# Hybrid layer: SSD, RG-LRU, attention and a convolutional gated FFN

A Trainium2 kernel in Tile, and a series of changes to it. Each change is traced through the code, then its result is given.

The kernel handles the sequence in four chunks of 512 tokens, the last one with 16 further tokens and 8 sample columns, so that its width `WL` is 536. Python generators for projection, attention, `ssd` and the small tail are passed to `mingle`, and each `yield` lets another stream add its instructions. In the projections and the FFN, TensorE multiplies fp32 values as `hi`/`lo` pairs summed in PSUM, while the vector, scalar and gpsimd engines evacuate, convolve and gate. Intermediate results such as `xbd`, `cts` and `mixT` go to DRAM and are read back by a later stage. Every tile belongs to a tag with a fixed number of slots, and the data dependencies together with slot reuse order the engines.

## The inputs

The reference program's inputs, by name, type and shape:

~~~text
x_prompt: float32 [1, 2048, 1024]
x_sample: float32 [8, 1, 1024]
cache_k: float32 [1, 160, 128, 6, 64]
cache_v: float32 [1, 160, 128, 6, 64]
page_table: int32 [8, 16]
state_ssm: float32 [1, 8, 6, 64, 128]
state_ssm_conv: float32 [1, 8, 3, 896]
state_rg: float32 [1, 8, 256]
state_rg_conv: float32 [1, 8, 3, 256]
state_ffn_conv: float32 [1, 8, 2, 2816]
meta_tokens: float32 [16, 1024]
norm1: float32 [1, 1024]
w_in: float32 [1, 1024, 2950]
ssd_conv_w: float32 [1, 4, 896]
ssd_conv_b: float32 [1, 896]
ssd_dt_bias: float32 [1, 6]
ssd_a_log: float32 [1, 6]
ssd_d: float32 [1, 6]
ssd_norm: float32 [1, 384]
q_norm: float32 [1, 64]
k_norm: float32 [1, 64]
sb_bias: float32 [1, 6]
sb_out_norm: float32 [1, 384]
rg_conv_w: float32 [1, 4, 256]
rg_conv_b: float32 [1, 256]
rg_wa: float32 [1, 4, 64, 64]
rg_ba: float32 [1, 4, 64]
rg_wx: float32 [1, 4, 64, 64]
rg_bx: float32 [1, 4, 64]
rg_lambda: float32 [1, 256]
rg_out_norm: float32 [1, 256]
w_out: float32 [1, 1024, 1024]
norm2: float32 [1, 1024]
w_up: float32 [1, 1024, 5632]
ffn_conv_w: float32 [1, 3, 2816]
ffn_conv_b: float32 [1, 2816]
w_down: float32 [1, 2816, 1024]
~~~

## The kernel

This version passes the check below. Parts that the changes do not touch are left out, as marked.

~~~python
from contextlib import ExitStack
import concourse.bass as bass
import concourse.tile as tile
from concourse import mybir
from concourse.bass import ds
from concourse.masks import make_identity
F32 = mybir.dt.float32
F32R = mybir.dt.float32r
I32 = mybir.dt.int32
BF16 = mybir.dt.bfloat16
AF = mybir.ActivationFunctionType
ALU = mybir.AluOpType
AX = mybir.AxisListType
PSUM = bass.MemoryType.PSUM
DRAM = bass.MemoryType.DRAM
D = 1024
NK = 8
T = 2064
NMETA = 16
NQ = 4
CH = 512
TAIL = 16
SOFF = 32
SMALL = 40
SCOL = CH + TAIL
WL = SCOL + 8
H = 6
HD = 64
NF = 22
EPS = 1e-6
NPAGE = 16
PACK = 2 * NK + 16 + 4 * H + 512 + 7 * 5 + 2 * 5 + NF * 4
C_ERF = 0.044715
C_TANH = 0.7978845608028654
def build(tc, a, o):
    nc = tc.nc
    ctx = ExitStack()
    with ctx:
        cp = ctx.enter_context(tc.tile_pool(name="cp", bufs=1))
        wp = ctx.enter_context(tc.tile_pool(name="wp", bufs=1))
        tp = ctx.enter_context(tc.tile_pool(name="tp", bufs=1))
        pm = ctx.enter_context(tc.tile_pool(name="pm", bufs=1, space=PSUM))
        dp = ctx.enter_context(tc.tile_pool(name="dp", bufs=1, space=DRAM))
        N = dict(
            t=6, xk=3, rb=2, hl=2, sz=6, R=2, ah_=3, al_=2, b4=3, su=5, lq=3, lk=2, lv=2, pg=3, pu=3, msm=8, ssm=10, dsm=11, mr=2, sr=4,
            dr=4, pr=2, ah=3, w=7, mm=3, mp=1, z=1, tr=1, acc=1, sd=1,
        )
        cur = ["m"]
        done = set()
        st = {}
        P = {}
        cnt = [0]
        def mk(pool, shape, dt, tag, bufs):
            cnt[0] += 1
            t = pool.tile(list(shape), dt, tag=tag, name=f"{tag}_{cnt[0]}", bufs=bufs)
            return t
        def const(shape, dt, tag):
            return mk(cp, shape, dt, tag, 1)
        def ps(tag):
            return mk(pm, [128, 512], F32, tag, N[tag])
        def mps():
            st["mps"] = i = st.get("mps", -1) + 1
            if "late" in st:
                return ps(("mm", "z", "mm", "sd", "mm", "tr", "mp", "acc")[i % 8])
            return ps("mp" if i % 4 == 3 and "fp" not in done else "mm")
        def two(a_, b_, free):
            st[a_] = 1 - st.get(a_, 1)
            return ps(b_ if st[a_] and free in done else a_)
        def zps():
            return two("z", "sd", ("ssd", 3))
        def trps():
            return two("tr", "mp", "fp")
        def tmp(tag="t"):
            return mk(tp, [128, WL + 3], F32, tag, N[tag])
        def hl():
            return mk(P["ph"], [128, WL], F32R, "hl", N["hl"])
        def sd(tag, dt=F32):
            if cur[0] == "p":
                return mk(P["ph"], [128, 516], dt, "pu", N["pu"])
            if cur[0] == "d":
                return mk(P["ap"], [128, 384], dt, "su", N["su"])
            return mk(P["ap"], [128, 516 if tag == "R" else 512], dt, tag, N[tag])
        def sm():
            k = cur[0] + "sm"
            return mk(tp, [128, 32], F32, k, N[k])
        def sr(n=30):
            k = cur[0] + "r"
            return mk(tp, [128, n], F32, f"{k}{n}", N[k] * (2 if n == 30 else 1))
        def ld(tag):
            return mk(P["ap"], [128, 512], F32R, tag, N[tag])
        def pg():
            return mk(P["ph"], [128, 384], F32, "pg", N["pg"])
        def b3(shape, dt=F32):
            return mk(P["ap"], shape, dt, "b4", N["b4"])
# ... lines 95 to 104 left out
        def dram(shape, tag):
            return mk(dp, shape, F32, tag, 1)
        def rows(t):
            return 128 if t < 4 else SMALL
        def ntok(c):
            return CH if c < 3 else WL
        def ntile(c):
            return 4 if c < 3 else 5
# ... lines 113 to 124 left out
        ysd = [dram([CH, 384], f"ysd{c}") for c in range(NQ)]
        def pieces(c):
            return [(0, CH)] if c < 3 else [(0, WL // 2), (WL // 2, WL // 2)]
        def rounded(hi, x, pool=False):
# ... lines 129 to 171 left out
            def quarter(name, n, q):
                return part(name, q, shape=(128, 2, n))
# ... lines 174 to 202 left out
        def wbuf(dt):
            return mk(wp, [128, 1024], dt, "w", N["w"])
        def fetch():
            nx = next(order, None)
            if nx is None:
                return
            key, src, shape = nx
            n = shape[1] * shape[2]
            if key[0] == "seven":
                _, i, f, nm = key
                if nm == "a11":
                    for x in ((i, f), (1 - i, f + 2 * i)):
                        if x[1] < NF and ("raw", *x) not in st:
                            st["raw", *x] = [mk(P["lp"], [128, 1024], F32, "raw", 4) for _ in range(2)]
                            for j, t in enumerate(st["raw", *x]):
                                nc.sync.dma_start(t, a["w_up"][x[0]][x[1] + j])
                two_ = None
                if nm[0] == "a":
                    t = wbuf(F32R)
                    two_ = [t[:, :512], t[:, 512:]]
                    c0 = 0 if nm == "a11" else 512
                    for j, t in enumerate(two_):
                        nc.sync.dma_start(t.bitcast(F32), kept["w_up", i, f + (nm == "a22")][j][:, c0:c0 + 512])
                raws.append((None, two_, key, shape, n))
            elif key[0] == "w_down4":
                two_ = [wbuf(F32R) for _ in range(2)]
                for j, t in enumerate(two_):
                    for i in range(2):
                        w = kept["w_down", key[1] + i, key[2] // 2][j].rearrange("p (f c) -> p f c", f=2)
                        c0 = key[2] % 2 * 256
                        nc.sync.dma_start(t[:, i * 512:(i + 1) * 512].rearrange("p (f c) -> p f c", f=2).bitcast(F32), w[:, :, c0:c0 + 256])
                raws.append((None, two_, key, shape, n))
            elif key in kept:
                two_ = [wbuf(F32R) for _ in range(2)]
                for j, t in enumerate(two_):
                    nc.sync.dma_start(t[:, :n].bitcast(F32), kept[key][j])
                raws.append((None, two_, key, shape, n))
            else:
                raw = wbuf(F32)
                nc.sync.dma_start(raw[:, :n], src)
                raws.append((raw, None, key, shape, n))
        def sums(i, f, nm):
            r0, r1 = st["raw", i, f]
            s_ = st["sums", i, f] = st.get(("sums", i, f), {})
            def new(k, x, y, op):
                s_[k] = mk(P["ph"], [128, 516], F32, "pu", N["pu"])[:, :512]
                nc.gpsimd.tensor_tensor(s_[k], x, y, op)
# ... lines 250 to 260 left out
            return hi, lo
        def split_part():
            if raws:
                raw, two_, key, shape, n = raws.pop(0)
                if key[0] == "seven" and two_ is None:
                    two_ = sums(*key[1:])
                if two_ is None:
                    two_ = hi, lo = wbuf(F32R), wbuf(F32R)
                    st["nw"] = nw = st.get("nw", 0) + 1
                    far = key[0] in ("w_out", "w_up", "w_down")
                    rounded(hi[:, :n], raw[:, :n], nw > 2 and not far)
                    (nc.gpsimd if far else nc.vector).tensor_tensor(lo[:, :n], raw[:, :n], hi[:, :n].bitcast(F32), ALU.subtract)
                    kept[key] = dram([2, 128, n], "ws" + "_".join(map(str, key)))
                    for j, t in enumerate(two_):
                        nc.sync.dma_start(kept[key][j], t[:, :n].bitcast(F32))
                parts.append([t[:, :n].rearrange("p (k c) -> p k c", k=shape[1]) for t in two_])
                fetch()
        def wpart():
            while len(parts) < 2 and raws:
                split_part()
            return parts.pop(0)
# ... lines 282 to 302 left out
        def spread(rs, c):
# ... lines 304 to 315 left out
            return rb
        def split(hi, lo, x):
            rounded(hi, x)
            nc.vector.tensor_tensor(lo, x, hi.bitcast(F32), ALU.subtract)
        def split_gain(hi, lo, x, g):
            r = nc.scalar.activation(hi, x, AF.Copy, scale=g)
            nc.vector.scalar_tensor_tensor(lo, x, g, hi.bitcast(F32), ALU.mult, ALU.subtract)
            return r
# ... lines 324 to 327 left out
        def rms_rows(x, r, n):
            sq = sd("R").bitcast(BF16)
            ss = sr(1)
            nc.scalar.activation(sq[:r, :n], x, AF.Square, accum_out=ss[:r])
            return rstd(ss[:r], 1, n)
# ... lines 333 to 381 left out
        def softplus_into(out, x, r, n, sign=1.0):
            l = log1p_exp_neg_abs(x, r, n)
            m = sm()
            nc.vector.tensor_scalar(m[:r, :n], x, sign, 0.0, ALU.mult, ALU.max)
            nc.vector.tensor_tensor(out, m[:r, :n], l[:r, :n], ALU.add)
# ... lines 387 to 390 left out
            nc.sync.dma_start(v, a[name])
            return v, w
        def samp_out(dst, v, w, taps):
            nc.sync.dma_start(dst[:, :, 0:taps - 2, :], v[:, :, 1:taps - 1, :])
            nc.sync.dma_start(dst[:, :, taps - 2, :], w)
        def conv(outs, c, wts, j, hs, taps, samp, nsamp, rb=None, buf=None):
            W = ntok(c)
            nt = CH if c < 3 else CH + TAIL
            nh = taps - 1
            buf = tmp() if buf is None else buf
            acc = tmp()
            nc.scalar.copy(buf[:, 0:nh], hs[:, j, :])
            for p, c0, n in outs:
                evac(buf[:, nh + c0:nh + c0 + n], p[:, :n], None if rb is None else rb[:, c0:c0 + n])
                if rb is None:
                    nc.scalar.activation(acc[:, c0:c0 + n], p[:, :n], AF.Identity,
                                         bias=wts[:, j, taps:taps + 1], scale=wts[:, j, taps - 1:taps])
            if rb is not None:
                nc.scalar.activation(acc[:, :W], buf[:, nh:nh + W], AF.Identity,
                                     bias=wts[:, j, taps:taps + 1], scale=wts[:, j, taps - 1:taps])
            for q in range(nh):
                nc.vector.scalar_tensor_tensor(acc[:, :nt], buf[:, q:q + nt], wts[:, j, q:q + 1], acc[:, :nt],
                                               ALU.mult, ALU.add)
            nc.scalar.copy(hs[:, j, :], buf[:, nt:nt + nh])
            if c == 3:
                for q in range(nh):
                    nc.vector.scalar_tensor_tensor(acc[:, SCOL:SCOL + 8], samp[:, j, q, :], wts[:, j, q:q + 1],
                                                   acc[:, SCOL:SCOL + 8], ALU.mult, ALU.add)
                nc.scalar.copy(nsamp[:, j, :], buf[:, nh + SCOL:nh + SCOL + 8])
            return acc
        def norm1(c):
            W = ntok(c)
            hx = new_hx(None if c % 2 else P["ph"])
            st[c, "hx"] = hx
            if c == 0:
                xs = [tmp() if k < 7 else tmp("xk") for k in range(NK)]
                for k, x in enumerate(xs):
                    x_load(x, c, k)
                    if k in (0, 7):
                        fetch()
                for k, x in enumerate(xs):
                    st["x0"] = split_gain(hx[0][:, k, :W], hx[1][:, k, :W], x[:, :W], g1[:, k:k + 1])
                    if k == 1:
                        split_part()
                    yield 0.1
                st["xs"] = xs
                return
            ss = sr(10)
            for t in range(ntile(c)):
                r = rows(t)
                for i in range(2):
                    x = tmp("xk")
                    cs = slice(i * 512, i * 512 + 512)
                    nc.sync.dma_start(x[:r, :512], a["xp"][c * CH + t * 128:c * CH + t * 128 + 128, cs] if t < 4 else a["xs40"][:, cs])
                    with tc.issue_after(st["x0"].ins) if c == 1 else ExitStack():
                        nc.scalar.activation(x[:r, :512], x[:r, :512], AF.Square, accum_out=ss[:r, 2 * t + i:2 * t + i + 1])
                yield 0.0
            sv = ss[:, :10].rearrange("p (t i) -> p t i", i=2)
            s1 = sr(5)
            nc.vector.tensor_tensor(s1[:, 0:4], sv[:, 0:4, 0], sv[:, 0:4, 1], ALU.add)
            rs = [rstd(s1[:, 0:4], 4, D)]
            if c == 3:
                nc.vector.tensor_tensor(s1[:SMALL, 4:5], sv[:SMALL, 4:5, 0], sv[:SMALL, 4:5, 1], ALU.add)
                rs.append(rstd(s1[:SMALL, 4:5], 1, D))
            rb = spread(rs, c)
            for k in range(NK):
                x = tmp("xk")
                x_load(x, c, k)
                scaled(x, x, g1[:, k:k + 1], rb, W)
                split(hx[0][:, k, :W], hx[1][:, k, :W], x[:, :W])
                yield 0.1
        def norm_late(c):
            W, xs = ntok(c), st["xs"]
            sq = tmp("rb")
            for k, x in enumerate(xs):
                s2 = sq if k == 0 else tmp("xk")
                st["x0"] = nc.scalar.activation(s2[:, :W], x[:, :W], AF.Square)
                if k:
# ... lines 469 to 475 left out
        def scaled(out, x, g, rb, W):
            nc.vector.scalar_tensor_tensor(out[:, :W], x[:, :W], g, rb[:, :W], ALU.mult, ALU.mult)
        def inproj(c):
            hx = st[c, "hx"]
            W = ntok(c)
# ... lines 481 to 527 left out
            def out_z(t, p):
                r = rows(t)
                s = tmp()
                rs = 1.0 if rb is None else rsn[:, t:t + 1]
                nc.scalar.activation(s[:r, :384], p[:r, :384], AF.Sigmoid, scale=rs)
                nc.vector.scalar_tensor_tensor(st[c, "dtr"][:r, t, :], p[:r, 384:390], rs, dtb[:r], ALU.mult, ALU.add)
# ... lines 534 to 549 left out
            for j in range(7):
                w = wpart()
                outs = lin_T(w, hx, c)
                acc = conv(outs, c, cw, j, hist, 4, scv, nscv, rb)
                s = tmp()
                nc.scalar.activation(s[:, :W], acc[:, :W], AF.Sigmoid)
                nc.vector.tensor_tensor(s[:, :W], acc[:, :W], s[:, :W], ALU.mult)
                nc.sync.dma_start(xbd[c][j], s[:, :W])
                yield 5.2
                yield next(few, 0.0)
                if c == 3 and j == 3:
                    yield from post_v(ts, c)
                if j == 0:
                    st["rgl"]()
                    yield 2.0
                if j == 1:
                    yield from rglru_out(c)
                for _ in range(3):
                    yield next(nxt, 0.0)
            if c == 3:
                samp_out(o["sconvs"], scv, nscv, 4)
                nc.sync.dma_start(o["nsconv"], hist)
            done.add(("in", c))
        def none(*_):
            yield 0.0
        def squares(qc, b, c, r3):
            if not r3:
                r3.append(mk(P["ph"], [128, 3, WL], F32, "r3", 1))
            nc.scalar.activation(r3[0][:, b, :ntok(c)], qc[:, :ntok(c)], AF.Square)
        def sums_qk(qc, b, c, r3):
            W = ntok(c)
            r3 = r3[0]
            sq = r3[:, b, :]
            for c0, n in pieces(c):
                p = mps()
                nc.tensor.matmul(p[:, :n], pair, sq[:, c0:c0 + n], start=True, stop=True)
                st["sum"] = nc.scalar.activation(r3[:, b, c0:c0 + n], p[:, :n], AF.Identity, scale=1.0 / HD, bias=eps)
            yield 0.9
        def post_qk(qcs, c, which, r3):
            W = ntok(c)
            r3 = r3[0]
            with tc.issue_after(st["sum"].ins):
                nc.scalar.preload_act_table_set("natural_log_exp_and_others")
            nc.scalar.activation(r3[:, :, :W], r3[:, :, :W], AF.Ln)
            nc.scalar.activation(r3[:, :, :W], r3[:, :, :W], AF.Exp, scale=-0.5)
            for b, qc in enumerate(qcs):
                scaled(qc, qc, gq if which == "q" else gk, r3[:, b, :], W)
                hi, lo = r3[:, b, :].bitcast(F32R), hl()
                split(hi[:, :W], lo[:, :W], qc[:, :W])
                for j, v in enumerate((hi, lo)):
                    nc.sync.dma_start((qts if which == "q" else kts)[c][j, :, b, :], v[:, :CH].bitcast(F32))
                    if c == 3:
# ... lines 602 to 631 left out
        def rglru(hx, c):
            W = ntok(c)
# ... lines 634 to 676 left out
        def rglru_gates(xc, j, c, srg, nsrg, gr, sq):
            W = ntok(c)
# ... lines 679 to 713 left out
        def rglru_out(c):
            W = ntok(c)
            yT = st["yT"]
            sq = [mk(P["ph"], [128, WL], F32R, "hl", N["hl"]).bitcast(F32) for j in range(2)]
            for j in range(2):
                nc.scalar.activation(sq[j][:, :W], yT[j][:, :W], AF.Square)
            rb = rms_T(sq, c, ones, 256)
            for j in range(2):
                scaled(yT[j], yT[j], grg[:, j:j + 1], rb, W)
                nc.sync.dma_start(mixT[c][:, 6 + j, :], yT[j][:, :W])
            yield 1.0
        def mix_store(y, r, c, t, b0, g):
            p = ps("sd" if cur[0] == "d" else "tr")
            for b in range(3):
                nc.tensor.transpose(p[:, b * 128:b * 128 + r], y[:r, b * 128:(b + 1) * 128], ident[:r, :r])
            m = sd("al_")
            mv = m[:, :384].rearrange("p (b t) -> p b t", b=3)[:, :, :r]
            nc.vector.tensor_tensor(mv, p[:, :384].rearrange("p (b t) -> p b t", b=3)[:, :, :r],
                                    g[:, :, None].to_broadcast([128, 3, r]), ALU.mult)
            for c0, r0, n in ((t * 128, 0, 128),) if t < 4 else ((CH, 0, TAIL), (SCOL, SOFF, 8)):
                nc.sync.dma_start(mixT[c][:, b0:b0 + 3, c0:c0 + n], mv[:, :, r0:r0 + n])
        def ssd(c):
            W = ntok(c)
            nt_ = ntile(c)
            dtr, zs = st[c, "dtr"], st[c, "zs"]
            n = nt_ * H
            dt = mk(cp, [128, 5, H], F32, "dt", 1)
            dta = mk(cp, [128, 5, H], F32, "dta", 1)
            softplus_into(dt[:, :nt_, :].rearrange("p t h -> p (t h)"), dtr[:, :nt_, :].rearrange("p t h -> p (t h)"),
                          128, n)
            nc.vector.tensor_tensor(dta[:, :nt_, :], dt[:, :nt_, :], av[:, None, :].to_broadcast([128, nt_, H]), ALU.mult)
            yield 3.0
            for t in range(nt_):
                r = 128 if t < 4 else TAIL
                p = ps("sd")
                with tc.issue_after(st["pe"].ins):
                    nc.tensor.matmul(p[:H, :r], dta[:r, t, :], umask[:r, :r], start=True, stop=True)
                ct = sd("")
                nc.vector.tensor_copy(ct[:H, :r], p[:H, :r])
                nc.sync.dma_start(cts[c][t, :, :r], ct[:H, :r])
            yield 1.0
            for t in range(nt_):
                r = 128 if t < 4 else TAIL
                s0 = t * 128
                xbc = b3([128, 7, 128])
                if t == 4:
                    nc.vector.memset(xbc[:, :, TAIL:SOFF], 0.0)
                for c0, r0, n in ((s0, 0, 128),) if t < 4 else ((CH, 0, TAIL), (SCOL, SOFF, 8)):
                    nc.sync.dma_start(xbc[:, :, r0:r0 + n], xbd[c][:, :, c0:c0 + n].rearrange("j p t -> p j t"))
                sl = slice(0, r)
                cc = sm()
                p1 = ps("sd")
                nc.tensor.matmul(p1[:r, 0:H], umask[:r, :r], dta[:r, t, :], start=True, stop=True)
                nc.vector.tensor_copy(cc[:r, :H], p1[:r, 0:H])
                E = b3([128, 780])
# ... lines 769 to 782 left out
                ecum = E[:r, 768:774]
                px = ps("sd")
                for b in range(3):
                    nc.tensor.transpose(px[:r, b * 128:(b + 1) * 128], xbc[:, b, sl], ident)
                pxv = px[:r, :384].rearrange("p (h d) -> p h d", h=H)
                xdt = sd("sz")
                xdv = xdt[:r, :384].rearrange("p (h d) -> p h d", h=H)
                nc.vector.tensor_tensor(xdv, pxv, dt[:r, t, :, None].to_broadcast([r, H, HD]), ALU.mult)
                xD = sd("sz")
                xDv = xD[:r, :384].rearrange("p (h d) -> p h d", h=H)
                nc.vector.tensor_tensor(xDv, pxv, dv[:r, :, None].to_broadcast([r, H, HD]), ALU.mult)
                xe = sd("al_")
                xev = xe[:r, :384].rearrange("p (h d) -> p h d", h=H)
                nc.gpsimd.tensor_tensor(xev, xdv, Ev[:, :, r - 1:r].to_broadcast([r, H, HD]), ALU.mult)
                pb = ps("sd")
                for b in range(2):
                    nc.tensor.transpose(pb[:r, b * 128:(b + 1) * 128], xbc[:, 3 + b, sl], ident)
                bn = sd("ah_")
                nc.scalar.copy(bn[:r, :256], pb[:r, :256])
                pc = ps("sd")
                for g in range(2):
                    nc.tensor.matmul(pc[:r, g * 128:g * 128 + r], xbc[:, 3 + g, sl], xbc[:, 5 + g, sl], start=True, stop=True)
                cb = sd("R")
                cbv = cb[:r, :256].rearrange("p (g t) -> p g t", g=2)[:, :, :r]
                nc.vector.tensor_tensor(cbv, pc[:r, :256].rearrange("p (g t) -> p g t", g=2)[:, :, :r],
                                        umask[:r, None, :r].to_broadcast([r, 2, r]), ALU.mult)
                w = b3([128, H, 128])
                for g in range(2):
                    nc.vector.tensor_tensor(w[:r, g * 3:g * 3 + 3, :r], Ev[:, g * 3:g * 3 + 3, :],
                                            cbv[:, g:g + 1, :].to_broadcast([r, 3, r]), ALU.mult)
                yield 2.0
                hst = sst["h"]
                pi = ps("sd")
                for g in range(2):
                    nc.tensor.matmul(pi[:r, g * 192:(g + 1) * 192], xbc[:, 5 + g, sl], hst[:, g * 192:(g + 1) * 192],
                                     start=True, stop=True)
                y = sd("sz")
                if t == 4:
                    nc.vector.memset(y[:SMALL, :384], 0.0)
                yv = y[:r, :384].rearrange("p (h d) -> p h d", h=H)
                nc.vector.tensor_tensor(yv, pi[:r, :384].rearrange("p (h d) -> p h d", h=H),
                                        ecum[:, :, None].to_broadcast([r, H, HD]), ALU.mult)
                py = ps("sd")
                for h in range(H):
                    nc.tensor.matmul(py[:r, h * 64:(h + 1) * 64], w[:r, h, :r], xdt[:r, h * 64:(h + 1) * 64],
                                     start=True, stop=True)
                nc.vector.tensor_tensor(y[:r, :384], y[:r, :384], py[:r, :384], ALU.add)
                pst = ps("sd")
                for g in range(2):
                    nc.tensor.matmul(pst[:, g * 192:(g + 1) * 192], bn[:r, g * 128:(g + 1) * 128],
                                     xe[:r, g * 192:(g + 1) * 192], start=True, stop=True)
                hn = mk(cp, [128, 384], F32, "hst", 2)
                nc.vector.tensor_tensor(hn.rearrange("p (h d) -> p h d", h=H), hst.rearrange("p (h d) -> p h d", h=H),
                                        E[:, 774:780, None].to_broadcast([128, H, HD]), ALU.mult)
                nc.vector.tensor_tensor(hn, hn, pst[:, :384], ALU.add)
                sst["h"] = hn
                nc.gpsimd.tensor_tensor(y[:r, :384], y[:r, :384], xD[:r, :384], ALU.add)
                if t == 4:
                    nc.sync.dma_start(o["nssm"], hn)
                    yield from ssd_sample(y, xbc, dt, dta)
                    r = SMALL
                zt = sd("al_")
                nc.sync.dma_start(zt[:r, :384], zs[t][:r])
                nc.vector.tensor_tensor(y[:r, :384], y[:r, :384], zt[:r, :384], ALU.mult)
                rs = rms_rows(y[:r, :384], r, 384)
                nc.scalar.activation(y[:r, :384], y[:r, :384], AF.Copy, scale=rs)
                mix_store(y, r, c, t, 0, gssd)
                yield 2.0
        def ssd_sample(y, xbc, dt, dta):
            sl = slice(SOFF, SOFF + 8)
            pick = ident[0:SMALL, SOFF:SMALL]
            pd = ps("sd")
            for q, src in enumerate((dt, dta)):
                for b in range(3):
                    e = sd("R")[:, :128]
                    nc.vector.tensor_copy(e[:SMALL].rearrange("p (j d) -> p j d", j=2),
                                          src[:SMALL, 4, 2 * b:2 * b + 2, None].to_broadcast([SMALL, 2, HD]))
                    nc.tensor.matmul(pd[:, (q * 3 + b) * 8:(q * 3 + b) * 8 + 8], e[:SMALL], pick, start=True, stop=True)
            dts = mk(tp, [128, 3, 8], F32, "dts", 1)
            eas = mk(tp, [128, 3, 8], F32, "eas", 1)
            nc.vector.tensor_tensor(dts, pd[:, 0:24].rearrange("p (b s) -> p b s", b=3), xbc[:, 0:3, sl], ALU.mult)
            nc.scalar.activation(eas, pd[:, 24:48].rearrange("p (b s) -> p b s", b=3), AF.Exp)
            ys = mk(tp, [128, 3, SMALL], F32, "ysT", 1)
            nc.vector.memset(ys, 0.0)
            p = ps("sd")
            for j in range(4):
                nc.tensor.transpose(p[:8, j * 128:(j + 1) * 128], xbc[:, 3 + j, sl], ident)
            bc = b3([128, 780])
            nc.vector.tensor_copy(bc[:8, :512], p[:8, :512])
            bv = bc[:8, :512].rearrange("s (k g n) -> s k g n", k=2, g=2)
            for half in range(2):
                for b in range(3):
                    nc.sync.dma_start(bcd[:, half, :, b, :], bv[:, :, (b + half) // 2, :])
            yield 1.0
            for s in range(8):
                hs = sd("sz")[:, :384].rearrange("p (b n) -> p b n", b=3)
                nc.sync.dma_start(hs, a["s_ssm"][:, s])
                hn = sd("ah_")[:, :384].rearrange("p (b n) -> p b n", b=3)
                pr = sd("al_")[:, :384].rearrange("p (b n) -> p b n", b=3)
                bc = b3([128, 780])
                for half in range(2):
                    nc.sync.dma_start(bc[half * 64:(half + 1) * 64, :768], bcd[s, half].rearrange("k b n -> (k b n)").partition_broadcast(64))
                for k in range(2):
                    pv = bc[:, k * 384:(k + 1) * 384].rearrange("p (b n) -> p b n", b=3)
                    if k == 0:
                        nc.vector.tensor_tensor(hn, pv, dts[:, :, s:s + 1].to_broadcast([128, 3, 128]), ALU.mult)
                        nc.gpsimd.tensor_tensor(hs, hs, eas[:, :, s:s + 1].to_broadcast([128, 3, 128]), ALU.mult)
                        nc.vector.tensor_tensor(hn, hn, hs, ALU.add)
                        nc.sync.dma_start(o["ssms"][:, s], hn)
                    else:
                        nc.vector.tensor_tensor(pr, hn, pv, ALU.mult)
                nc.vector.tensor_reduce(ys[:, :, SOFF + s:SOFF + s + 1], pr, axis=AX.X, op=ALU.add)
                yield 2.0
            p = ps("sd")
            for b in range(3):
                nc.tensor.transpose(p[:SMALL, b * 128:(b + 1) * 128], ys[:, b, :], ident)
            nc.vector.tensor_copy(y[SOFF:SMALL, :384], p[SOFF:SMALL, :384])
            px = ps("sd")
            for b in range(3):
                nc.tensor.transpose(px[:SMALL, b * 128:(b + 1) * 128], xbc[:, b, 0:SMALL], ident)
            xD = sd("al_")
            nc.vector.tensor_tensor(xD[SOFF:SMALL, :384].rearrange("p (h d) -> p h d", h=H),
                                    px[SOFF:SMALL, :384].rearrange("p (h d) -> p h d", h=H),
                                    dv[SOFF:SMALL, :, None].to_broadcast([8, H, HD]), ALU.mult)
            nc.vector.tensor_tensor(y[SOFF:SMALL, :384], y[SOFF:SMALL, :384], xD[SOFF:SMALL, :384], ALU.add)
# ... lines 908 to 917 left out
        def stick(ps, rr, nk, bias, nbias, carry, mask):
            sz = sd("sz")
            R = sd("R")
# ... lines 921 to 1050 left out
        def attention_tail():
# ... lines 1052 to 1070 left out
            R_ = 96
# ... lines 1072 to 1115 left out
        def attention_sample():
# ... lines 1117 to 1127 left out
            def page_load(dst, src, i):
# ... lines 1129 to 1133 left out
                tc.add_manual_dep(issued[-1].ins, st["pe"].ins.name,
# ... lines 1135 to 1185 left out
        def outproj(c):
            W = ntok(c)
# ... lines 1188 to 1215 left out
            for k in range(NK):
                if late:
                    split_gain(hx[0][:, k, :W], hx[1][:, k, :W], xs[k][:, :W], g2[:, k:k + 1])
                else:
                    x = tmp("xk")
                    scaled(x, xs[k], g2[:, k:k + 1], rb, W)
                    split(hx[0][:, k, :W], hx[1][:, k, :W], x[:, :W])
            st[c, "rb2"] = rms_T([sq, s2], c, ones, D) if late else None
            yield 1.0
            st[c, "x2"] = xs
            st[c, "h2"] = hx
        def ffn(c):
            W = ntok(c)
            hx, xs, rb = st[c, "h2"], st[c, "x2"], st[c, "rb2"]
            sfv, nsfv = samp_state("s_ffn_conv", NF, 3) if c == 3 else (None, None)
            def gate(g):
                s = tmp()
                nc.scalar.activation(s[:, :W], g[:, :W], AF.Sigmoid)
                nc.vector.tensor_tensor(g[:, :W], g[:, :W], s[:, :W], ALU.mult)
                if rb is not None:
                    nc.gpsimd.tensor_tensor(g[:, :W], g[:, :W], rb[:, :W], ALU.mult)
                return g
            def token_sums():
                for n in range(4):
                    st["tt", n] = [mk(P["lp"], [128, 4, HW_], F32R, f"tt{n}{j}", 1) for j in range(2)]
                A, B = slice(0, HW_), slice(HW_, W)
                for k in range(4):
                    x = [tmp() for _ in range(2)]
                    for j in range(2):
                        nc.scalar.activation(x[j][:, :W], xs[k + 4 * j][:, :W], AF.Copy, scale=g2[:, k + 4 * j:k + 4 * j + 1])
                    t = []
                    t23 = mk(P["lp"], [128, WL], F32R, "a5", 2).bitcast(F32)
                    for n in range(4):
                        t.append(pg()[:, :HW_] if n < 2 else t23[:, (n - 2) * HW_:(n - 1) * HW_])
                        p, q = ((x[0][:, B], x[0][:, A]), (x[1][:, B], t[0]), (x[1][:, B], x[0][:, B]), (x[1][:, A], t[min(n, 1)]))[n]
                        nc.gpsimd.tensor_tensor(t[n], p, q, ALU.subtract)
                        hi, lo = [z[:, k, :] for z in st["tt", n]]
                        rounded(hi, t[n])
                        nc.vector.tensor_tensor(lo, t[n], hi.bitcast(F32), ALU.subtract)
            def seven(f, i, out):
                A, B = slice(0, HW_), slice(HW_, W)
                banks = [mps()[:, :HW_] for _ in range(3)]
                def x(k0, s):
                    return [h[:, k0:k0 + 4, s] for h in hx]
                def prod(b, xx, first=False):
                    wh, wl = wpart()
                    for k in range(4):
                        for j, (w_, h_) in enumerate(((wh, xx[0]), (wh, xx[1]), (wl, xx[0]))):
                            nc.tensor.matmul(banks[b], w_[:, k, :], h_[:, k, :], start=first and k == 0 and j == 0, stop=k == 3 and j == 2,
                                             skip_group_check=True)
                def add(o_, p, q):
                    nc.vector.tensor_tensor(o_, p, q, ALU.add)
                prod(0, x(0, A), True)
                p1 = mk(P["lp"], [128, HW_], F32, "p1", 2)
                nc.scalar.copy(p1, banks[0])
                yield 1.4
                prod(1, st["tt", 1], True)
                v = pg()[:, :HW_]
                add(v, banks[1], p1)
                yield 1.4
                prod(2, st["tt", 0], True)
                yield 1.4
                prod(0, x(4, A))
                nc.scalar.copy(out[0][:, A], banks[0])
                yield 1.4
                prod(1, st["tt", 2])
                u = pg()[:, :HW_]
                add(u, banks[1], p1)
                add(out[1][:, B], banks[2], u)
# ... lines 1285 to 1291 left out
            def finish(f, g, u):
                hi, lo = act(f)
                nc.vector.tensor_tensor(g[:, :W], g[:, :W], u, ALU.mult)
                rounded(hi[:, :W], g[:, :W])
                nc.vector.tensor_tensor(lo[:, :W], g[:, :W], hi[:, :W].bitcast(F32), ALU.subtract)
                acts[f] = hi, lo
            def up(f):
                wg = wpart()
# ... lines 1300 to 1303 left out
                ou = lin_T(wu, hx, c)
                hi, lo = act(f)
                for p, c0, n in ou:
                    s_ = slice(c0, c0 + n)
                    nc.vector.tensor_tensor(g[:, s_], g[:, s_], p[:, :n], ALU.mult)
                rounded(hi[:, :W], g[:, :W])
                nc.vector.tensor_tensor(lo[:, :W], g[:, :W], hi[:, :W].bitcast(F32), ALU.subtract)
                yield 5.2
                up.out = (hi, lo)
            def act(f):
                tag = "ah" if c == 0 or f % 5 < 3 else "xk" if f % 5 == 3 else "b4"
                if tag == "ah":
                    return [mk(P["ph"], [128, WL], F32R, t, N["ah"]) for t in ("ah", "al")]
                if tag == "xk":
                    return [mk(tp, [128, WL + 3], F32R, tag, N[tag])[:, :WL] for _ in range(2)]
                if c < 3:
                    return [mk(tp, [128, WL + 3], F32R, "rb", N["rb"])[:, :WL] for _ in range(2)]
                return [mk(P["lp"], [128, WL], F32R, "a5", 2) for _ in range(2)]
            def down(g, i):
                wh, wl = wpart()
                nd = NK // len(g)
                if c == 3 and i == 0 and len(g) == 4:
                    cells = [(d, c0, n, mps()) for d in range(nd) for c0, n in pieces(c)]
                    for xx in ((0, 1), (2, 3)):
                        for d, c0, n, p in cells:
                            for x in xx:
                                hi, lo = acts[g[x]]
                                for j, (w_, x_) in enumerate(((wh, hi), (wh, lo), (wl, hi))):
                                    nc.tensor.matmul(p[:, :n], w_[:, x, d * 128:d * 128 + 128], x_[:, c0:c0 + n], start=(x == 0 and j == 0),
                                                     stop=(x == 3 and j == 2))
                    for d, c0, n, p in cells:
                        nc.vector.tensor_tensor(xs[d][:, c0:c0 + n], xs[d][:, c0:c0 + n], p[:, :n], ALU.add)
                    yield 0.65 * len(g) * nd
                    return
                for d in range(i * nd, (i + 1) * nd):
                    ds_ = slice((d - i * nd) * 128, (d - i * nd) * 128 + 128)
                    for c0, n in pieces(c):
                        s_ = slice(c0, c0 + n)
                        p = mps()
                        for x, f in enumerate(g):
                            hi, lo = acts[f]
                            for j, (w_, x_) in enumerate(((wh, hi), (wh, lo), (wl, hi))):
                                nc.tensor.matmul(p[:, :n], w_[:, x, ds_], x_[:, s_], start=(x == 0 and j == 0),
                                                 stop=(x == len(g) - 1 and j == 2))
                        nc.vector.tensor_tensor(xs[d][:, s_], xs[d][:, s_], p[:, :n], ALU.add)
                    yield 0.65 * len(g)
            acts, ups = {}, {}
            HW_ = W // 2
            if c == 3:
                token_sums()
            for kind, f, i in ffn_plan(c):
                if kind == "seven" and i == 0:
                    bufs = [tmp() for _ in range(2)]
                    yield from seven(f, i, [b[:, 2:2 + W] for b in bufs])
                    for j, b in enumerate(bufs):
                        nc.gpsimd.tensor_tensor(b[:, 2:2 + W], b[:, 2:2 + W], rb[:, :W], ALU.mult)
                        ups[f + j] = gate(conv((), c, fw, f + j, fhist, 3, sfv, nsfv, rb, b))
                    continue
                if kind == "seven":
                    uc = [mk(P["lp"], [128, WL], F32, "uc", 2)[:, :W] for _ in range(2)]
                    yield from seven(f, i, uc)
                    continue
# ... lines 1366 to 1387 left out
        def chain(*gens):
            for g in gens:
                yield from g
        def wait(*keys):
            for k in keys:
                while k not in done:
                    yield None
# ... lines 1395 to 1416 left out
        def then(g, *keys):
            yield from g
            done.update(keys)
        side = ExitStack()
        P["ap"] = side.enter_context(tc.tile_pool(name="ap", bufs=1, side="right"))
        early = ExitStack()
        P["ph"] = early.enter_context(tc.tile_pool(name="hp", bufs=1))
        def switch():
            early.close()
            P["ph"] = ctx.enter_context(tc.tile_pool(name="fp", bufs=1))
# ... lines 1427 to 1431 left out
        def switch_late():
            side.close()
            P["lp"] = ctx.enter_context(tc.tile_pool(name="lp", bufs=1, side="right"))
# ... lines 1435 to 1497 left out
        mingle((
# ... lines 1499 to 1501 left out
            ("s", chain(*(chain(wait(("in", c)), then(attention(c), ("att", c))) for c in range(3)),
                        wait("fp"), then(attention_tail(), "tail"), then(attention(3), ("att", 3))),
             lambda: 3.45 if "fp" in done else 4.7),
            ("d", chain(*(chain(wait(("in", c)), then(ssd(c), ("ssd", c))) for c in range(NQ))), 7.5),
            ("p", chain(wait("fp", ("ffn", 0)), then(small(), "small")), 10.0),
        ))
_FLAT = ("w_inT", "w_zdt", "w_v", "w_out", "w_up", "w_down")
_OUTS = {
# ... lines 1510 to 1513 left out
def layout(inp):
# ... lines 1515 to 1525 left out
    def col(n):
        return f[n].reshape(-1, 128).T
    def head(n):
        return np.tile(f[n][0], 2)[:, None]
    def taps(wt, b, nb):
        return np.concatenate([wt[0], b], 0).reshape(-1, nb, 128).transpose(2, 1, 0).reshape(128, -1)
# ... lines 1532 to 1535 left out
    heads = np.tile(np.concatenate([f[n][0] for n in ("ssd_dt_bias", "ssd_a_log", "ssd_d", "sb_bias")]), (128, 1))
# ... lines 1537 to 1541 left out
    def chans(s, nb):
        return s.reshape(8, -1, nb, 128).transpose(3, 2, 1, 0)
# ... lines 1544 to 1550 left out
    def seg(s, n):
        return w[:, :, s:s + n].reshape(4, 2, 128, n).transpose(0, 2, 1, 3)
# ... lines 1553 to 1559 left out
    c["b48"] = np.tile(bias, 8)[:, None]
    i = np.arange(TAIL)
    c["m96"] = np.tile((i[None, :] < i[:, None]), (H, 1)).astype(np.float32)
# ... lines 1563 to 1569 left out
    def chans(s):
        return np.ascontiguousarray(s.transpose(3, 2, 1, 0).reshape(1, 8, s.shape[2], -1))
    def rows(s):
        return np.ascontiguousarray(s.transpose(2, 1, 0).reshape(s.shape[2], -1))
    def prompt(s):
        return np.ascontiguousarray(s.transpose(2, 1, 0).reshape(1, 1, s.shape[2], -1))
# ... lines 1576 to 1583 left out
def program(nc, arrays):
    a, o = {}, {}
    for n, x in arrays.items():
        ap = nc.dram_tensor("in_" + n, x.shape, mybir.dt.from_np(x.dtype), kind="ExternalInput").ap()
        a[n] = ap
    for n, s in _OUTS.items():
        o[n] = nc.dram_tensor("out_" + n, s, F32, kind="ExternalOutput").ap()
# ... lines 1591 to 1607 left out
~~~

## The check

Each version is built for the chip and then run in the instruction-level simulator with its race detector on. The run must end, and the outputs must be finite and agree with the reference within bounds. A version can fail by a data race (a PSUM bank conflict among them), a semaphore race, a deadlock, NaN or inf, wrong values, a read of memory that it has not written, or a refusal by the build. The simulator fills memory that was never written with NaN and refuses most reads of bytes that still belong to an earlier tile. Tile gives a tile its slot at its first write; tiles of one tag take their slots in the order in which the code first writes them, while other ready work may be reordered; a deadlock over slots is found when the kernel is built.

## Change 1, to the kernel above

This one passes the check and is taken as given; some later changes start from it.

~~~diff
--- before.py
+++ after.py
@@ -562,7 +562,7 @@
                 if j == 0:
                     st["rgl"]()
                     yield 2.0
-                if j == 1:
+                if j == 2:
                     yield from rglru_out(c)
                 for _ in range(3):
                     yield next(nxt, 0.0)
@@ -827,6 +827,7 @@
                     nc.tensor.matmul(py[:r, h * 64:(h + 1) * 64], w[:r, h, :r], xdt[:r, h * 64:(h + 1) * 64],
                                      start=True, stop=True)
                 nc.vector.tensor_tensor(y[:r, :384], y[:r, :384], py[:r, :384], ALU.add)
+                yield 0.6
                 pst = ps("sd")
                 for g in range(2):
                     nc.tensor.matmul(pst[:, g * 192:(g + 1) * 192], bn[:r, g * 128:(g + 1) * 128],
@@ -846,8 +847,9 @@
                 nc.vector.tensor_tensor(y[:r, :384], y[:r, :384], zt[:r, :384], ALU.mult)
                 rs = rms_rows(y[:r, :384], r, 384)
                 nc.scalar.activation(y[:r, :384], y[:r, :384], AF.Copy, scale=rs)
+                yield 0.6
                 mix_store(y, r, c, t, 0, gssd)
-                yield 2.0
+                yield 0.2
         def ssd_sample(y, xbc, dt, dta):
             sl = slice(SOFF, SOFF + 8)
             pick = ident[0:SMALL, SOFF:SMALL]
~~~

## Change 2, on top of change 1

~~~diff
--- before.py
+++ after.py
@@ -397,7 +397,7 @@
             W = ntok(c)
             nt = CH if c < 3 else CH + TAIL
             nh = taps - 1
-            buf = tmp() if buf is None else buf
+            buf = tmp()
             acc = tmp()
             nc.scalar.copy(buf[:, 0:nh], hs[:, j, :])
             for p, c0, n in outs:
@@ -416,7 +416,7 @@
                 for q in range(nh):
                     nc.vector.scalar_tensor_tensor(acc[:, SCOL:SCOL + 8], samp[:, j, q, :], wts[:, j, q:q + 1],
                                                    acc[:, SCOL:SCOL + 8], ALU.mult, ALU.add)
-                nc.scalar.copy(nsamp[:, j, :], buf[:, nh + SCOL:nh + SCOL + 8])
+                nc.vector.tensor_copy(nsamp[:, j, :], buf[:, nh + SCOL:nh + SCOL + 8])
             return acc
         def norm1(c):
             W = ntok(c)
@@ -430,8 +430,6 @@
                         fetch()
                 for k, x in enumerate(xs):
                     st["x0"] = split_gain(hx[0][:, k, :W], hx[1][:, k, :W], x[:, :W], g1[:, k:k + 1])
-                    if k == 1:
-                        split_part()
                     yield 0.1
                 st["xs"] = xs
                 return
@@ -794,11 +792,13 @@
                 xe = sd("al_")
                 xev = xe[:r, :384].rearrange("p (h d) -> p h d", h=H)
                 nc.gpsimd.tensor_tensor(xev, xdv, Ev[:, :, r - 1:r].to_broadcast([r, H, HD]), ALU.mult)
+                yield 0.7
                 pb = ps("sd")
                 for b in range(2):
                     nc.tensor.transpose(pb[:r, b * 128:(b + 1) * 128], xbc[:, 3 + b, sl], ident)
                 bn = sd("ah_")
                 nc.scalar.copy(bn[:r, :256], pb[:r, :256])
+                yield 0.5
                 pc = ps("sd")
                 for g in range(2):
                     nc.tensor.matmul(pc[:r, g * 128:g * 128 + r], xbc[:, 3 + g, sl], xbc[:, 5 + g, sl], start=True, stop=True)
@@ -810,7 +810,7 @@
                 for g in range(2):
                     nc.vector.tensor_tensor(w[:r, g * 3:g * 3 + 3, :r], Ev[:, g * 3:g * 3 + 3, :],
                                             cbv[:, g:g + 1, :].to_broadcast([r, 3, r]), ALU.mult)
-                yield 2.0
+                yield 0.8
                 hst = sst["h"]
                 pi = ps("sd")
                 for g in range(2):
@@ -822,6 +822,7 @@
                 yv = y[:r, :384].rearrange("p (h d) -> p h d", h=H)
                 nc.vector.tensor_tensor(yv, pi[:r, :384].rearrange("p (h d) -> p h d", h=H),
                                         ecum[:, :, None].to_broadcast([r, H, HD]), ALU.mult)
+                yield 0.6
                 py = ps("sd")
                 for h in range(H):
                     nc.tensor.matmul(py[:r, h * 64:(h + 1) * 64], w[:r, h, :r], xdt[:r, h * 64:(h + 1) * 64],
~~~

The change makes `conv` always take a new `buf` from `tmp()`, moves the `nsamp` copy to the vector engine, drops `split_part` from `norm1`, and divides `ssd` with more yields. Two things are to be checked: whether the `su` tiles of `ssd` stay live across the added yields, and whether every column of `buf` that `conv` reads is written on each call, including `outs` of `()`.

`su` has five slots, and `sd` gives them out only while `cur[0] == "d"`. At the yield of 0.7 `xdt`, `xD` and `xe` are live; at 0.5 `bn` joins them. `cb` is the fifth and ends with the products into `w`, so `y` takes its slot and five are held at the yield before `py`. The next `su` tile, `zt` or at `t == 4` the first `e` of `ssd_sample`, comes after the readers of the four other than `y`. These tiles stay live and fit.

In `ffn`, `seven` fills `b[:, 2:2 + W]`, gpsimd scales it by `rb`, and `conv((), c, fw, f + j, fhist, 3, sfv, nsfv, rb, b)` hands it over. The line `buf = tmp()` now discards that `b`. Into the new tile goes only `nc.scalar.copy(buf[:, 0:nh], hs[:, j, :])`, columns 0 and 1, since an empty `outs` gives the `evac` loop no trip.

`rb` is not None, so the `Identity` activation reads `buf[:, nh:nh + W]`, columns 2 to 537. Nothing wrote them, and the six `t` slots have been reused throughout, so the bytes still belong to an earlier `t` tile. The read is refused; a chip would convolve stale data.

Verdict: it reads memory that it has not written, or goes out of bounds.

Result: the version read memory that it had not written, or went out of bounds.

~~~text
RuntimeError: Attempt to read data for sbuf tensor t_5323_27695 (id: 3921) accessed memory that's potentially conflicting with
  - t_1645_8004 (line 55, 
~~~

## Change 3, on top of change 1

~~~diff
--- before.py
+++ after.py
@@ -794,11 +794,13 @@
                 xe = sd("al_")
                 xev = xe[:r, :384].rearrange("p (h d) -> p h d", h=H)
                 nc.gpsimd.tensor_tensor(xev, xdv, Ev[:, :, r - 1:r].to_broadcast([r, H, HD]), ALU.mult)
+                yield 0.7
                 pb = ps("sd")
                 for b in range(2):
                     nc.tensor.transpose(pb[:r, b * 128:(b + 1) * 128], xbc[:, 3 + b, sl], ident)
                 bn = sd("ah_")
                 nc.scalar.copy(bn[:r, :256], pb[:r, :256])
+                yield 0.5
                 pc = ps("sd")
                 for g in range(2):
                     nc.tensor.matmul(pc[:r, g * 128:g * 128 + r], xbc[:, 3 + g, sl], xbc[:, 5 + g, sl], start=True, stop=True)
@@ -810,7 +812,7 @@
                 for g in range(2):
                     nc.vector.tensor_tensor(w[:r, g * 3:g * 3 + 3, :r], Ev[:, g * 3:g * 3 + 3, :],
                                             cbv[:, g:g + 1, :].to_broadcast([r, 3, r]), ALU.mult)
-                yield 2.0
+                yield 0.8
                 hst = sst["h"]
                 pi = ps("sd")
                 for g in range(2):
@@ -822,6 +824,7 @@
                 yv = y[:r, :384].rearrange("p (h d) -> p h d", h=H)
                 nc.vector.tensor_tensor(yv, pi[:r, :384].rearrange("p (h d) -> p h d", h=H),
                                         ecum[:, :, None].to_broadcast([r, H, HD]), ALU.mult)
+                yield 0.6
                 py = ps("sd")
                 for h in range(H):
                     nc.tensor.matmul(py[:r, h * 64:(h + 1) * 64], w[:r, h, :r], xdt[:r, h * 64:(h + 1) * 64],
~~~

The change adds yields in `ssd` after `xe`, after the copy into `bn` and before `py`, and shortens the yield after `w`. Two things are to be checked: whether each `sd` bank has been read by its last user in `ssd` before another tile takes it, and whether the `su` and `b4` tiles held across the new yields leave slots for every later first write.

`sd` is one bank (`sd=1`). `px` is read by the products into `xdv` and `xDv`, both before the yield of 0.7. `pb` is read by the copy into `bn` before the yield of 0.5, `pc` by the product into `cbv` before 0.8, and `pi` by the product into `yv` before 0.6. At each yield the last reader of the bank therefore already stands in the code, and whichever tile takes the bank next is ordered behind that reader.

`su` has five slots and serves only the stream with `cur[0] == "d"`. Live at the yields are three (`xdt`, `xD`, `xe`), then four with `bn`, four after `cb` has been read into `w`, and five when `y` takes the slot of `cb`. The next first write, `zt` or at `t == 4` the first `e` of `ssd_sample`, follows `py`, `pst` and the add of `xD`, none of which needs it.

`b4` has three slots: `xbc` and `E` are held at the first two yields, and `w` is added at the last two. The next `b3` call of this stream is `bc` or the following `xbc`, after `py` has read `w`, so a slot comes free.

Verdict: it passes the check.

Result: the version passed the check.

## Change 4, to the kernel above

~~~diff
--- before.py
+++ after.py
@@ -416,7 +416,7 @@
                 for q in range(nh):
                     nc.vector.scalar_tensor_tensor(acc[:, SCOL:SCOL + 8], samp[:, j, q, :], wts[:, j, q:q + 1],
                                                    acc[:, SCOL:SCOL + 8], ALU.mult, ALU.add)
-                nc.scalar.copy(nsamp[:, j, :], buf[:, nh + SCOL:nh + SCOL + 8])
+                nc.vector.tensor_copy(nsamp[:, j, :], buf[:, nh + SCOL:nh + SCOL + 8])
             return acc
         def norm1(c):
             W = ntok(c)
@@ -430,8 +430,6 @@
                         fetch()
                 for k, x in enumerate(xs):
                     st["x0"] = split_gain(hx[0][:, k, :W], hx[1][:, k, :W], x[:, :W], g1[:, k:k + 1])
-                    if k == 1:
-                        split_part()
                     yield 0.1
                 st["xs"] = xs
                 return
@@ -746,8 +744,7 @@
             for t in range(nt_):
                 r = 128 if t < 4 else TAIL
                 p = ps("sd")
-                with tc.issue_after(st["pe"].ins):
-                    nc.tensor.matmul(p[:H, :r], dta[:r, t, :], umask[:r, :r], start=True, stop=True)
+                nc.tensor.matmul(p[:H, :r], dta[:r, t, :], umask[:r, :r], start=True, stop=True)
                 ct = sd("")
                 nc.vector.tensor_copy(ct[:H, :r], p[:H, :r])
                 nc.sync.dma_start(cts[c][t, :, :r], ct[:H, :r])
@@ -1244,9 +1241,8 @@
                     for j in range(2):
                         nc.scalar.activation(x[j][:, :W], xs[k + 4 * j][:, :W], AF.Copy, scale=g2[:, k + 4 * j:k + 4 * j + 1])
                     t = []
-                    t23 = mk(P["lp"], [128, WL], F32R, "a5", 2).bitcast(F32)
                     for n in range(4):
-                        t.append(pg()[:, :HW_] if n < 2 else t23[:, (n - 2) * HW_:(n - 1) * HW_])
+                        t.append(pg()[:, :HW_])
                         p, q = ((x[0][:, B], x[0][:, A]), (x[1][:, B], t[0]), (x[1][:, B], x[0][:, B]), (x[1][:, A], t[min(n, 1)]))[n]
                         nc.gpsimd.tensor_tensor(t[n], p, q, ALU.subtract)
                         hi, lo = [z[:, k, :] for z in st["tt", n]]
@@ -1322,19 +1318,6 @@
             def down(g, i):
                 wh, wl = wpart()
                 nd = NK // len(g)
-                if c == 3 and i == 0 and len(g) == 4:
-                    cells = [(d, c0, n, mps()) for d in range(nd) for c0, n in pieces(c)]
-                    for xx in ((0, 1), (2, 3)):
-                        for d, c0, n, p in cells:
-                            for x in xx:
-                                hi, lo = acts[g[x]]
-                                for j, (w_, x_) in enumerate(((wh, hi), (wh, lo), (wl, hi))):
-                                    nc.tensor.matmul(p[:, :n], w_[:, x, d * 128:d * 128 + 128], x_[:, c0:c0 + n], start=(x == 0 and j == 0),
-                                                     stop=(x == 3 and j == 2))
-                    for d, c0, n, p in cells:
-                        nc.vector.tensor_tensor(xs[d][:, c0:c0 + n], xs[d][:, c0:c0 + n], p[:, :n], ALU.add)
-                    yield 0.65 * len(g) * nd
-                    return
                 for d in range(i * nd, (i + 1) * nd):
                     ds_ = slice((d - i * nd) * 128, (d - i * nd) * 128 + 128)
                     for c0, n in pieces(c):
~~~

The change takes all four `t` tiles of `token_sums` from `pg()`, removes the special four-block branch of `down`, `split_part` in `norm1` and an `issue_after` in `ssd`, and moves the `nsamp` copy to the vector engine. Two things are to be checked: whether a `pg` slot is free when `t[3]` is first written, and whether the general loop of `down` forms the same sums for `c == 3`.

`pg` has three slots, and `token_sums` has no yield, so its tiles follow one another. `t[1]` reads `t[0]`, `t[2]` reads only `x`, and `t[3]` reads `t[min(n, 1)]`, which is `t[1]`. Besides these, each `t[n]` is read by `rounded` and by the subtraction into `lo`. When `t[3]` is first written, all readers of `t[0]` stand before it and none waits on `t[3]`; with `t[1]` and `t[2]` that makes three live tiles.

In `down`, `len(g) == 4` gives `nd` 2. For `i == 0`, `ds_` equals the removed slice `d * 128:d * 128 + 128`. Each cell of 268 columns gets the same 12 matmuls in the same order, with the start at `x == 0` and the stop at `x == 3`, and the loop needs one bank at a time instead of four.

Elsewhere, `wpart` splits while `len(parts) < 2`, so the first call makes up the dropped split with at most six live `w` tiles out of seven. The `cts` matmuls still depend on `dta` and on the bank. The `nsamp` copy moves the same values.

Verdict: it passes the check.

Result: the version passed the check.

## Change 5, on top of change 4

~~~diff
--- before.py
+++ after.py
@@ -397,7 +397,7 @@
             W = ntok(c)
             nt = CH if c < 3 else CH + TAIL
             nh = taps - 1
-            buf = tmp() if buf is None else buf
+            buf = tmp()
             acc = tmp()
             nc.scalar.copy(buf[:, 0:nh], hs[:, j, :])
             for p, c0, n in outs:
@@ -740,7 +740,7 @@
             softplus_into(dt[:, :nt_, :].rearrange("p t h -> p (t h)"), dtr[:, :nt_, :].rearrange("p t h -> p (t h)"),
                           128, n)
             nc.vector.tensor_tensor(dta[:, :nt_, :], dt[:, :nt_, :], av[:, None, :].to_broadcast([128, nt_, H]), ALU.mult)
-            yield 3.0
+            yield 1.0
             for t in range(nt_):
                 r = 128 if t < 4 else TAIL
                 p = ps("sd")
~~~

The change makes `conv` always take a new `buf` from `tmp()`, whatever its caller passes, and shortens the yield in `ssd` after `dta` from 3.0 to 1.0. Two things are to be checked: whether the `buf` that `conv` reads holds the up-projection when `ffn` calls it with `outs` of `()`, and whether the `cts` matmuls of `ssd` still find `dta` and an `sd` bank when issued earlier.

`seven` writes columns `2:2 + W` of each tile in `bufs`, gpsimd multiplies them by `rb`, and `ffn` passes the tile as the last argument of `conv((), c, fw, f + j, fhist, 3, sfv, nsfv, rb, b)`. The changed line takes another `t` tile and ignores `b`. `seven` needs the `tt` tiles that `token_sums` makes only for `c == 3`, so `W` is 536, and `nh` is 2.

Into the new `buf` goes `nc.scalar.copy(buf[:, 0:nh], hs[:, j, :])`, columns 0 and 1. The loop over `outs` has no trip. As `rb` is not None, the `Identity` activation then reads `buf[:, nh:nh + W]`, columns 2 to 537, of which none was written. All `tmp()` calls share six `t` slots, so those bytes still belong to an earlier `t` tile and the read is refused. A chip would convolve that stale data.

The `cts` matmuls are sound: `dta` is written before the yield and their read depends on it. Each `p` is read by the copy into `ct` before the next takes the `sd` bank, and the yield's number allocates nothing.

Verdict: it reads memory that it has not written, or goes out of bounds.

Result: the version read memory that it had not written, or went out of bounds.

~~~text
RuntimeError: Attempt to read data for sbuf tensor t_5327_27699 (id: 3925) accessed memory that's potentially conflicting with
  - t_1624_7778 (line 55, 
~~~
